# A change to a kernel

A Trainium2 kernel in raw Bass. Each change is traced through the code before it is run; then its result is given, and at the end why.

## The inputs

From the reference program:

~~~python
D_MODEL = 1024
BATCH = 1
SEQ = 256
DEPTH = 2
N_MIXERS = 2
HEAD_DIM = 64
N_HEADS = D_MODEL // HEAD_DIM
N_RWKV = (DEPTH + 1) // 2
N_MOBA = DEPTH // 2
DECAY_LORA = max(32, int(round(1.8 * D_MODEL ** 0.5 / 32)) * 32)
AAA_LORA = max(32, int(round(1.8 * D_MODEL ** 0.5 / 32)) * 32)
GATE_LORA = max(32, int(round(0.6 * D_MODEL ** 0.8 / 32)) * 32)
GN_EPS = HEAD_DIM * 1e-5
MOBA_BLOCK = 256
MOBA_TOPK = 3
Q_CHUNK = 128
ROPE_THETA = 10000.0
D_FF = -(-8 * D_MODEL // (3 * 256)) * 256
ALPHA = (2 * DEPTH) ** 0.25
BETA = (8 * DEPTH) ** -0.25
LN_EPS = 1e-5
DEPTH_2 = 1
N_MEM = 256
D_MIX = D_MODEL
ML_HEADS = 4
ML_DH = D_MIX // 2 // ML_HEADS
ML_W = ML_HEADS * ML_DH
ML_CHUNK = 64
CONV_W = 4
FX_HEADS = 8
FX_DH = (D_MIX - ML_W) // FX_HEADS
FX_W = FX_HEADS * FX_DH
Q_BLOCK = 128
X_HEADS = 4
X_DH = D_MODEL // X_HEADS
D_FF_2 = 4 * D_MODEL
EPS = 1e-6
IN_SIZES = (2 * ML_W, ML_W, ML_W, ML_HEADS, ML_HEADS, FX_W, FX_W, FX_W, FX_HEADS)
def setup_inputs(seed=0):
    out = dict(first_inputs(seed))
    for name, value in second_inputs(seed + 1).items():
        if name != "x":
            out[name + "_2"] = value
    return out
def setup_inputs(seed=0):
    import zlib
    import numpy as np
    out = dict(_drawn_inputs(seed))
    spreads = {}
    factors = {'rwkv_w1': 7.351,
     'rwkv_w2': 7.217,
     'rwkv_a0': 5.047,
     'rwkv_k_k': 7.266,
     'rwkv_k_a': 4.284,
     'rwkv_gn_g': 4.895,
     'rwkv_gn_b': 7.794,
     'ml_conv_b_2': 8.0,
     'ml_b_i_2': 64.0,
     'ml_b_f_2': 31.176,
     'fx_b_f_2': 26.648,
     'ln_x_2': 5.053,
     'ln_mem_2': 3.577}
    for name, (base, spread) in spreads.items():
        noise = np.random.default_rng([zlib.crc32(name.encode()), seed]).standard_normal(out[name].shape)
        drawn = base * np.exp(spread * noise) if base else spread * noise
        out[name] = __import__('jax').numpy.asarray(drawn.astype(out[name].dtype))
    for name, factor in factors.items():
        out[name] = (out[name] * factor).astype(out[name].dtype)
    return out
~~~

## The kernel

This version passes the check below. Parts that the changes do not touch are left out, as marked.

~~~python
from contextlib import ExitStack
import numpy as np
import concourse.bass as bass
from concourse import mybir
F32 = mybir.dt.float32
F32R = mybir.dt.float32r
ALU = mybir.AluOpType
ACT = mybir.ActivationFunctionType
AX_X = mybir.AxisListType.X
P = 128
T = 256
TT = T // P
C = 1024
KT = C // P
HD = 64
NEG = -1.0e30
SLAB = 2048
RAW = 3
WS = 3
ALPHA = (2 * 2) ** 0.25
LN_EPS = 1e-5
GN_EPS = HD * 1e-5
RMS_EPS = 1e-6
DECAY = float(np.exp(-0.5))
LORA = 64
GLORA = 160
D_FF = 2816
D_FF2 = 4096
IN_COLS = 3600
NL = 7
def constants():
    i = np.arange(P)[:, None]
    j = np.arange(P)[None, :]
    c = {}
    c["ident"] = i == j
    c["headones"] = i // HD == j // HD
    c["strict"] = i < j
    c["incl"] = i <= j
    for n in range(NL):
        s = 1 << n
        c[f"level{n}"] = (i // (2 * s) == j // (2 * s)) & (i // s < j // s)
    c["level0T"] = (i // 2 == j // 2) & (i > j)
    c["reset"] = np.broadcast_to(np.arange(2 * T)[None, :] % P != 0, (P, 2 * T))
    c["headsel"] = i // HD == np.arange(2)[None, :]
    inv = np.float32(10000.0) ** (-np.arange(0, HD, 2, dtype=np.float32) / np.float32(HD))
    ang = np.arange(T, dtype=np.float32)[:, None] * inv[None, :]
    f = np.arange(P) % (HD // 2)
    c["cos"] = np.cos(ang).T[f]
    c["sin"] = np.sin(ang).T[f]
    rot = np.zeros((P, P), np.float32)
    for m in range(P):
        if m % HD < HD // 2:
            rot[m + HD // 2, m] = -1.0
        else:
            rot[m - HD // 2, m] = 1.0
    c["rot"] = rot
    low = np.where(j <= i, 0.0, NEG)
    c["causal"] = np.concatenate([low, np.zeros((P, P)), low], axis=1)
    c["nomask"] = np.zeros((P, 2 * T))
    c["onesrow"] = np.ones((P, P))
    c["gatesel"] = np.concatenate([np.broadcast_to(i == h, (P, P)) for h in range(12)], axis=1)
    return {k: np.ascontiguousarray(v, dtype=np.float32) for k, v in c.items()}
def weight_plan():
    plan, start = [], {}
    def section(name, slabs):
        start[name] = len(plan)
        plan.extend(slabs)
    def wide(src, layer, c0, n):
        return [("wide", src, layer, 0, c0 + 256 * i) for i in range(n)]
    def tall(src, layer, n):
        return [("tall", src, layer, 2 * i, 0) for i in range(n)]
    section("rkv", [s for n in range(3) for s in wide("rwkv_w_rkv", n, 0, 4)])
    section("rwkv_o", tall("rwkv_w_o", 0, 4))
    for layer in range(2):
        slabs = []
        for j in range(D_FF // 256 + 1):
            if j < D_FF // 256:
                slabs += wide("ffn_w_in", layer, 256 * j, 1) + wide("ffn_w_in", layer, D_FF + 256 * j, 1)
            if j:
                slabs.append(("tall", "ffn_w_down", layer, 2 * (j - 1), 0))
        if layer == 1:
            section("qkv", [wide("moba_w_qkv", 0, n * C + 256 * g, 1)[0] for g in range(4) for n in range(3)])
            section("moba_o", tall("moba_w_o", 0, 4))
        section(f"ffn{layer}", slabs)
    section("ml_qk", wide("w_in_2", 0, 0, 4))
    section("ml_v", wide("w_in_2", 0, 1024, 2))
    section("ml_o", wide("w_in_2", 0, 1536, 2))
    section("fx_qk", wide("w_in_2", 0, 2056, 4))
    section("fx_v", wide("w_in_2", 0, 3080, 2))
    section("x_k", wide("w_xkv_2", 0, 0, 4))
    section("x_v", wide("w_xkv_2", 0, C, 4))
    section("mix_o", tall("w_out_2", 0, 4))
    section("x_q", wide("w_xq_2", 0, 0, 4))
    section("x_o", tall("w_xo_2", 0, 4))
    slabs = []
    for j in range(D_FF2 // 256 + 1):
        if j < D_FF2 // 256:
            slabs += wide("w_ff1_2", 0, 256 * j, 1)
        if j:
            slabs.append(("tall", "w_ff2_2", 0, 2 * (j - 1), 0))
    section("ff2", slabs)
    return plan, start
PARAMS = [("rwkv_mu", 6 * KT), ("rwkv_w0", KT), ("rwkv_a0", KT), ("rwkv_k_k", KT), ("rwkv_k_a", KT),
          ("rwkv_r_k", KT), ("ln_mix_g", 2 * KT), ("ln_mix_b", 2 * KT), ("ln_ffn_g", 2 * KT), ("ln_ffn_b", 2 * KT),
          ("ln1_2", KT), ("ln_x_2", KT), ("ln_mem_2", KT), ("ln2_2", KT), ("ml_conv_w_2", 4 * KT),
          ("ml_conv_b_2", KT), ("ml_norm_2", 4)]
PCOL = {}
for _name, _n in PARAMS:
    PCOL[_name] = sum(n for _, n in PARAMS[:len(PCOL)])
N_PARAMS = sum(n for _, n in PARAMS)
CONST_SETS = {
    "base": ["ident", "causal"],
    "rwkv": ["headones", "strict", "incl"] + [f"level{n}" for n in range(NL)] + ["level0T", "reset", "headsel"],
    "rope": ["cos", "sin", "rot"],
    "gates": ["gatesel"],
}
def const_columns(which):
    at, out = 0, {}
    table = constants()
    for name in CONST_SETS[which]:
        out[name] = (at, table[name].shape[1])
        at += table[name].shape[1]
    return out, at
def over(ap, n):
    return ap.unsqueeze(1).broadcast_to([ap.shape[0], n, ap.shape[1]])
def along(ap, n):
    return ap.unsqueeze(2).broadcast_to([ap.shape[0], ap.shape[1], n])
def build(nc, d, out, upto=99):
    plan, first = weight_plan()
    n_slabs = len(plan)
    with ExitStack() as ctx:
        def sb(name, shape, dt=F32, where=None):
            return (where or ctx).enter_context(nc.sbuf_tensor(name, shape, dt))
        def sem(name):
            return ctx.enter_context(nc.semaphore(name))
        ps = ctx.enter_context(nc.psum_tensor("ps", [P, 8, 512], F32))
        w_raw = sb("w_raw", [P, RAW, SLAB])
        w_hi = sb("w_hi", [P, WS, SLAB], F32R)
        w_lo = sb("w_lo", [P, WS, SLAB], F32R)
        x_tm = sb("x_tm", [P, TT, C])
        mix_hi = sb("mix_hi", [P, KT, T], F32R)
        mix_lo = sb("mix_lo", [P, KT, T], F32R)
        cols_b, n_b = const_columns("base")
        base_c = sb("base_c", [P, n_b])
        par = sb("par", [P, N_PARAMS])
        stats = sb("stats", [P, TT, 2, 6])
        mv = sb("mv", [P, TT, 2])
        sd = sb("sd", [P, TT])
        rstd = sb("rstd", [P, TT])
        shift = sb("shift", [P, TT])
        square = sb("square", [P, TT])
        eps_c = sb("eps_c", [P, 3])
        mx = sb("mx", [P, 8])
        sm = sb("sm", [P, 8])
        rs = sb("rs", [P, 8])
        ident = base_c[:, 0:P]
        causal = base_c[:, P:4 * P]
        with ExitStack() as a_rw:
            ar = sb("ar", [P, KT, TT, 2, P], where=a_rw)
            k_fm, r_fm = (ar[:, :, :, n, :].rearrange("p a t c -> p (a t) c") for n in range(2))
            rk_sel = sb("rk_sel", [P, KT, 2], where=a_rw)
            v_tm = sb("v_tm", [P, TT, C], where=a_rw)
            cols_r, n_r = const_columns("rwkv")
            rw_c = sb("rw_c", [P, n_r], where=a_rw)
            tanh_w = sb("tanh_w", [LORA, T], where=a_rw)
            lora_a = sb("lora_a", [LORA, T], where=a_rw)
# ... lines 167 to 222 left out
        with ExitStack() as a:
            ma_q, ma_k, ma_q2, ma_k2, rt = (sb(n, [P, 2, T], where=a) for n in
                                                  ("ma_q", "ma_k", "ma_q2", "ma_k2", "rt"))
            ma_vv = sb("ma_vv", [P, 2, TT, 256], where=a)
            ma_s = sb("ma_s", [P, 4, 3 * P], where=a)
            ma_p = sb("ma_p", [P, 4, 3 * P], where=a)
            ma_o = sb("ma_o", [P, 2, T], where=a)
            rope_c = sb("rope_c", [P, 2 * T + P], where=a)
        with ExitStack() as a:
            conv_out = sb("conv_out", [P, KT, T], where=a)
            ml_v = sb("ml_v", [P, TT, 512], where=a)
            ml_o = sb("ml_o", [P, TT, 512], where=a)
            fx_q = sb("fx_q", [P, 4, T], where=a)
            fx_k = sb("fx_k", [P, 4, T], where=a)
            fx_v = sb("fx_v", [P, TT, 512], where=a)
            se_s = sb("se_s", [P, 4, 3 * P], where=a)
            se_p = sb("se_p", [P, 4, 3 * P], where=a)
            bias = sb("bias", [P, 4, 3 * P], where=a)
            zf, za, ones_t, gi = (sb(n, [12, T], where=a) for n in ("zf", "za", "ones_t", "gi"))
            gst = sb("gst", [HD, T], where=a)
            tc = sb("tc", [P, TT, HD], where=a)
            em = sb("em", [P, 8], where=a)
            den = sb("den", [P, 8], where=a)
            ml_rs = sb("ml_rs", [P, 8], where=a)
            se_o = sb("se_o", [P, 2, T], where=a)
            ml_y = x_fm[:, 0:4, :].rearrange("p a (b c) -> p (a b) c", c=P)
            ml_sq = x_fm[:, 4:8, :].rearrange("p a (b c) -> p (a b) c", c=P)
        with ExitStack() as a:
            xq_fm = sb("xq_fm", [P, KT, T], where=a)
            cr_s = sb("cr_s", [P, 4, 512], where=a)
            cr_p = sb("cr_p", [P, 4, 512], where=a)
            cr_o = sb("cr_o", [P, 2, T], where=a)
            zero_m = sb("zero_m", [P, T], where=a)
        raw_loaded = [sem(f"raw_loaded{i}") for i in range(RAW)]
        hi_done, lo_dve, lo_pool, slab_done = sem("hi_done"), sem("lo_dve"), sem("lo_pool"), sem("slab_done")
        dve_step, act_step, pool_step = sem("dve_step"), sem("act_step"), sem("pool_step")
        consts_loaded, par_loaded, x_loaded, xt_loaded = (
            sem("consts_loaded"), sem("par_loaded"), sem("x_loaded"), [sem("xt_loaded0"), sem("xt_loaded1")])
        lora1_loaded, lora2_loaded, lora2_used = sem("lora1_loaded"), sem("lora2_loaded"), sem("lora2_used")
        out_stored = sem("out_stored")
        eps_set = sem("eps_set")
        def lo_engine(i):
            return ("dve", i // 2 + 1) if i % 2 == 0 else ("pool", i // 2 + 1)
        def wait_slab(eng, i, r=0, per=0):
            who, n = lo_engine(i)
            eng.wait_ge(lo_dve if who == "dve" else lo_pool, n + r * (per // 2))
        def wview(w, i, kind):
            v = w[:, i % WS, :]
            return v.rearrange("p (k n) -> p k n", k=8 if kind == "wide" else 2)
        pe_step = sem("pe_step")
        HEADS = [0, 2, 1, 3]
        mixed_ready = sem("mixed_ready")
        mix_hi_done, mix_lo_done = sem("mix_hi_done"), sem("mix_lo_done")
        lora1_mm, lora1_out = sem("lora1_mm"), sem("lora1_out")
        proj_taken = sem("proj_taken")
        aux_ready, aux_taken = sem("aux_ready"), sem("aux_taken")
        kk2_ready, rkr_ready, cum_ready, exp_done, prep_ready = (
            sem(n) for n in ("kk2_ready", "rkr_ready", "cum_ready", "exp_done", "prep_ready"))
        inv_ready = [sem(f"inv_ready{t}") for t in range(TT)]
        inv_taken = [sem(f"inv_taken{t}") for t in range(TT)]
        nt_taken = [sem(f"nt_taken{t}") for t in range(TT)]
        yvar_ready, ysd_ready, y_ready, rwkv_lo_done = (
            sem(n) for n in ("yvar_ready", "ysd_ready", "y_ready", "rwkv_lo_done"))
        bonus_ready = sem("bonus_ready")
        gate_lora_loaded, cprev_ready, kmod_ready, kk_ready, a_ready, ymean_ready, ysq_ready, yrs_ready = (
            sem(n) for n in ("gate_lora_loaded", "cprev_ready", "kmod_ready", "kk_ready", "a_ready", "ymean_ready",
                             "ysq_ready", "yrs_ready"))
        (A_W, A_A, A_KK, A_BON, A_BK, A_U0, A_SA0, A_ST, A_U1, A_SA1, A_Y, A_G, A_YT) = range(13)
        PREP = (A_W, A_A, A_KK, A_BON, A_BK)
        SLOTS = [(A_W,), (A_U0, A_A,), (A_SA0, A_KK,), (A_ST, A_YT,), (A_U1,), (A_SA1,), (A_Y, A_BON,), (), (A_BK, A_G,), (), (), ()]
        def slot_steps(g, slot):
            steps = [(g + 1 if k in PREP else g - 2 if k == A_YT else g - 1, k) for k in SLOTS[slot]]
            return [(n, k) for n, k in steps if 0 <= n < 4]
        def v_bank(i):
            return 2 + i % 2
        tail_steps = [(3, A_U0), (2, A_YT)] + [(3, k) for k in (A_SA0, A_ST, A_U1, A_SA1, A_Y, A_G, A_YT)]
        aux_order = [(0, k) for k in PREP] + [s for g in range(4) for i in range(12) for s in slot_steps(g, i)] + tail_steps
        aux_at = lambda g, k: aux_order.index((g, k))
        INV = 2 + 2 * (NL - 1)
        INVR = 3 + 2 * (NL - 1)
        MIXES = [("r", 0), ("k", 2), ("w", 1), ("a", 4), ("v", 3), ("g", 5)]
        stat_ready, sd_ready, xn_ready, tr_ready, xfm_ready, xhi_ready, xlo_ready, xtm_ready = (
            sem(n) for n in ("stat_ready", "sd_ready", "xn_ready", "tr_ready", "xfm_ready", "xhi_ready",
                             "xlo_ready", "xtm_ready"))
        gain_loaded = sem("gain_loaded")
        ffn_act, ffn_taken, hid_hi_done, hid_ready = (
            sem(n) for n in ("ffn_act", "ffn_taken", "hid_hi_done", "hid_ready"))
        p_taken = sem("p_taken")
        late_loaded = sem("late_loaded")
        rot_ready, rope_done, scores_ready, masked_ready, exp_ready, p_ready, pt_ready, pt_taken = (
            sem(n) for n in ("rot_ready", "rope_done", "scores_ready", "masked_ready", "exp_ready", "p_ready",
                             "pt_ready", "pt_taken"))
        o_ready, o_taken, o_lo_done = sem("o_ready"), sem("o_taken"), sem("o_lo_done")
        conv_ready, silu_ready, gate_mm, gate_abs, gate_ln, gate_rows, gate_tr, gate_cols, em_ready = (
            sem(n) for n in ("conv_ready", "silu_ready", "gate_mm", "gate_abs", "gate_ln", "gate_rows", "gate_tr",
                             "gate_cols", "em_ready"))
        row_ready, row_taken, w_ready, ml_var, ml_sd, ml_ready, ml_tr, ml_fm = (
            sem(n) for n in ("row_ready", "row_taken", "w_ready", "ml_var", "ml_sd", "ml_ready", "ml_tr", "ml_fm"))
        bank_done = sem("bank_done")
        rstd_ready, xn0_ready, xn_act, xn_dve = sem("rstd_ready"), sem("xn0_ready"), sem("xn_act"), sem("xn_dve")
        mem_loaded, final_ready = sem("mem_loaded"), sem("final_ready")
        NORMS = [
            ("mix0", ("ln_mix_g", 0), ("ln_mix_b", 0), 0, True), ("ffn0", ("ln_ffn_g", 0), ("ln_ffn_b", 0), 0, True),
            ("mix1", ("ln_mix_g", KT), ("ln_mix_b", KT), 0, True), ("ffn1", ("ln_ffn_g", KT), ("ln_ffn_b", KT), 0, True),
            ("ln1", ("ln1_2", 0), None, 2, False), ("mem", ("ln_mem_2", 0), None, 2, False),
            ("lnx", ("ln_x_2", 0), None, 2, False), ("ln2", ("ln2_2", 0), None, 2, False),
            ("final", None, None, 2, False)]
        FM_NORMS = [0, 1, 2, 4, 5, 6, 7]
        FFN = {"ffn0": (first["ffn0"], 11, 0, 2, 4), "ffn1": (first["ffn1"], 11, 11, 2, 4), "ff2": (first["ff2"], 16, 22, 6, 2)}
        FFN_PEEL = 3
        def ffn_slabs(name, j):
            s0, n = FFN[name][:2]
            w = 1 if name == "ff2" else 2
            at = s0 + (w + 1) * j - (1 if j else 0)
            return (list(range(at, at + w)) if j < n else []), (at + (w if j < n else 0) if j else None)
        P_FIRST = {"qkv": 0, "ml_qk": 12, "ml_v": 16, "ml_o": 18, "fx_qk": 20, "fx_v": 24, "x_k": 26, "x_v": 30, "x_q": 34}
        def memory_slab(n):
            return first["x_k"] + n
        U_MOBA, U_ML, U_FX, U_X = 0, 16, 20, 28
        O_MOBA, O_FX, O_X = 0, 4, 8
        O_ML = 4
        CAUSAL = [(0, 0, P), (1, P, 3 * P)]
        FULL = [(0, 0, T), (1, T, 2 * T)]
        BLOCKS = {"causal": [(0, 0, 0), (P, 1, 0), (2 * P, 1, 1)],
                  "full": [(0, 0, 0), (T, 1, 0), (P, 0, 1), (T + P, 1, 1)]}
        def pcol(name, n=0):
            return par[:, PCOL[name] + n:PCOL[name] + n + 1]
        def chain(eng, s):
            count = [0]
            def link(ins):
                count[0] += 1
                ins.then_inc(s, 1)
                eng.wait_ge(s, count[0])
            return link
        block = ctx.enter_context(nc.Block())
        @block.sync
        def _(sp):
            def load_wa(g):
                for dst, src in ((w2, d["w2"]), (a2, d["a2"])):
                    sp.dma_start(dst[:, :], src[:, 256 * g:256 * g + 256]).then_inc(lora2_loaded, 16)
            def load_g(g):
                at = slice(256 * g, 256 * g + 256)
                for dst, src in ((g2, d["g2"][0:P]), (g2b, d["g2"][P:GLORA])):
                    sp.dma_start(dst[:, :], src[:, at]).then_inc(gate_lora_loaded, 16)
                for dst, src in ((gn_g, d["gn_g"]), (gn_b, d["gn_b"])):
                    sp.dma_start(dst[:, :], src[:, at].partition_broadcast(P)).then_inc(gate_lora_loaded, 16)
            sp.dma_start(par[:, :], d["params"]).then_inc(par_loaded, 16)
            for n, k in enumerate((slice(0, KT // 2), slice(KT // 2, KT))):
                sp.dma_start(xt[:, k, :], d["xT"][:, k]).then_inc(xt_loaded[n], 16)
            def load(i, r=0, per=0):
                if i >= RAW:
                    wait_slab(sp, i - RAW, r, per)
                src = d["weights"][i + r * per] if per else d["weights"][i]
                sp.dma_start(w_raw[:, i % RAW, :], src).then_inc(raw_loaded[i % RAW], 16)
            for i in range(18):
                if i == 17:
                    sp.wait_ge(rwkv_lo_done, 4)
                load(i)
                if i == 11:
# ... lines 382 to 403 left out
        def _(act):
# ... lines 405 to 429 left out
            nc.scalar.dma_start(w1[:, :, :], d["w1"]).then_inc(lora1_loaded, 16)
            nc.scalar.dma_start(a1[:, :, :], d["a1"]).then_inc(lora1_loaded, 16)
            nc.scalar.dma_start(g1[:, :, :], d["g1"]).then_inc(lora1_loaded, 16)
# ... lines 433 to 474 left out
            def step(g, k):
# ... lines 476 to 499 left out
                else:
                    z = z.rearrange("p (a b) -> p a b", a=2)
                    if g:
                        act.wait_ge(rwkv_lo_done, g)
# ... lines 504 to 539 left out
            def after(i, r=0, per=0):
                hi(i + WS, r, per)
# ... lines 542 to 655 left out
            ffn("ffn0")
            norm(1, x_tm)
            after(first["ffn0"] + 32)
            for g in range(-1, 4):
# ... lines 660 to 667 left out
                if g >= 0:
                    for u in range(4 * g, 4 * g + 4):
                        take_pt(U_MOBA + u, ma_p, 3 * P)
                    take_o(O_MOBA + g, 3, ma_o, slice(2 * g, 2 * g + 2))
            for i in range(3):
                after(first["moba_o"] + i)
            norm(2, x_tm)
            after(first["moba_o"] + 3)
            ffn("ffn1")
            norm_tokens(3, x_tm)
            norm(4, x_tm)
            after(first["ffn1"] + 32)
# ... lines 680 to 733 left out
            take_o(O_FX, 3, se_o, slice(4, 6), O_ML + 3)
# ... lines 735 to 745 left out
            take_o(O_FX + 3, 3, se_o, slice(6, 8), O_ML + 4)
            for i in range(3):
                after(first["mix_o"] + i)
            norm(6, x_tm)
            after(first["mix_o"] + 3)
# ... lines 751 to 755 left out
            for u in range(4):
                take_o(O_X + u, u, cr_o, slice(2 * u, 2 * u + 2))
            nc.scalar.dma_start(gain[:, 0, :], d["final_g"].partition_broadcast(P)).then_inc(gain_loaded, 16)
            for i in range(3):
                after(first["x_o"] + i)
            norm(7, x_tm)
            after(first["x_o"] + 3)
# ... lines 763 to 769 left out
        def _(pool):
# ... lines 771 to 850 left out
            for q, last in enumerate((first["rwkv_o"] + 3, first["ffn0"] + 32, first["moba_o"] + 3)):
# ... lines 852 to 858 left out
        def _(dve):
# ... lines 860 to 955 left out
            def mix_out_low(g):
                dve.wait_ge(aux_taken, aux_at(g, A_YT) + 1)
                V.tensor_tensor(mix_lo[:, 2 * g:2 * g + 2, :], y_fm[:, :, :], mix_hi[:, 2 * g:2 * g + 2, :].bitcast(F32),
                                ALU.subtract).then_inc(rwkv_lo_done, 1)
# ... lines 960 to 1042 left out
            def after(i, r=0, per=0):
                lo(i + WS, r, per)
# ... lines 1045 to 1114 left out
                 .then_inc(xlo_ready, 1)
            def norm(q, *how):
                norm_tokens(q, *how)
                feature_major(q, 1)
                low_part(q, 0)
                feature_major(q, 2)
                for i in range(1, 4):
                    low_part(q, i)
            def scale_stream():
                dve.wait_ge(rstd_ready, 8)
                dve.wait_ge(gain_loaded, 128)
                for t in range(TT):
                    link(V.scalar_tensor_tensor(x_tm[:, t, :], x_tm[:, t, :], mv[:, t, 0:1], gain[:, 0, :],
                                                ALU.subtract, ALU.mult))
                    V.scalar_tensor_tensor(x_tm[:, t, :], x_tm[:, t, :], rstd[:, t:t + 1], gain[:, 1, :],
                                           ALU.mult, ALU.add).then_inc(stat_ready, 1)
            def ffn(name):
                s0, n, h0, per, rounds = FFN[name]
                slabs = per * (2 if name == "ff2" else 3)
                def step(j, r=0):
                    up, down = ffn_slabs(name, j)
                    if j < n:
                        dve.wait_ge(slab_done, up[-1] + 1 + r * slabs)
                        dve.wait_ge(ffn_act, h0 + j + 1 + r * per)
                        if h0 + j >= 2:
                            dve.wait_ge(hid_hi_done, h0 + j - 1 + r * per)
                        if name == "ff2":
                            V.scalar_tensor_tensor(hid[:, j % 2, :], ps[:, 4 + 2 * (j % 2), :], 0.0, act_f[:, j % 2, :],
                                                   ALU.max, ALU.mult).then_inc(ffn_taken, 1)
                        else:
                            V.tensor_tensor(hid[:, j % 2, :], act_f[:, j % 2, :], ps[:, 5 + 2 * (j % 2), :],
                                            ALU.mult).then_inc(ffn_taken, 1)
                        for i in up:
                            after(i, r, slabs)
                        dve.wait_ge(hid_hi_done, h0 + j + 1 + r * per)
                        V.tensor_tensor(hid_lo[:, j % 2, :], hid[:, j % 2, :], hid_hi[:, j % 2, :].bitcast(F32),
                                        ALU.subtract).then_inc(hid_ready, 1)
                    if 0 < j < n:
                        after(down, r, slabs)
                for j in range(FFN_PEEL):
                    step(j)
                with dve.Fori(0, rounds) as r:
                    for j in range(FFN_PEEL, FFN_PEEL + per):
                        step(j, r)
                for j in range(FFN_PEEL + per * rounds, n + 1):
                    step(j)
            def masked(u, s, tiles, mask):
                dve.wait_ge(scores_ready, u + 1)
                for t, c0, c1 in tiles:
                    n = 2 * (u % 4) + t
                    ins = V.tensor_tensor_reduce(out=s[:, u % 4, c0:c1], in0=ps[:, 4 + u % 4, c0:c1], in1=mask(u, t, c0, c1),
                                                 scale=1.0, scalar=-3.0e38, op0=ALU.add, op1=ALU.max,
                                                 accum_out=rs[:, n:n + 1])
                link(ins)
                n = 2 * (u % 4)
                V.tensor_scalar(mx[:, n:n + 2], rs[:, n:n + 2], -1.0, None, ALU.mult).then_inc(masked_ready, 1)
            def probs(u, s, tiles):
                dve.wait_ge(exp_ready, u + 1 - (4 if u >= U_ML else 0))
                n = 2 * (u % 4)
                link(V.reciprocal(rs[:, n:n + 2], sm[:, n:n + 2]))
                for t, c0, c1 in tiles:
                    ins = V.tensor_scalar(s[:, u % 4, c0:c1], s[:, u % 4, c0:c1], rs[:, n + t:n + t + 1], None, ALU.mult)
                ins.then_inc(p_ready, 1)
            def out_low(o, o_sb, f2):
                dve.wait_ge(o_taken, o + 1)
                V.tensor_tensor(mix_lo[:, f2, :], o_sb[:, :, :], mix_hi[:, f2, :].bitcast(F32),
                                ALU.subtract).then_inc(o_lo_done, 1)
            def causal_mask(u, t, c0, c1):
                return causal[:, c0:c1]
            after(first["rwkv_o"] + 2)
            dve.wait_ge(x_loaded, 16)
            norm(0, x_tm, ALPHA, first["rwkv_o"] + 3, 1)
            after(first["rwkv_o"] + 3)
            ffn("ffn0")
            dve.wait_ge(xtm_ready, 2)
            norm(1, x_tm, ALPHA, first["ffn0"] + 32, 2)
            after(first["ffn0"] + 32)
            dve.wait_ge(late_loaded, 80)
            cos, sin = rope_c[:, 0:T], rope_c[:, T:2 * T]
            def rope(g, n):
                src, dst, c = ((ma_q, ma_q2, HD ** -0.5), (ma_k, ma_k2, 1.0))[n]
                dve.wait_ge(rot_ready, 2 * g + n + 1)
                for m in range(2):
                    V.scalar_tensor_tensor(rt[:, m, :], ps[:, 3, T * m:T * m + T], c, sin, ALU.mult, ALU.mult)
                    ins = V.scalar_tensor_tensor(dst[:, m, :], src[:, m, :], c, cos, ALU.mult, ALU.mult)
                link(ins)
                V.tensor_tensor(dst[:, :, :], dst[:, :, :], rt[:, :, :], ALU.add).then_inc(rope_done, 1)
            for g in range(-1, 4):
                if g >= 0:
                    for u in range(4 * g, 4 * g + 4):
                        masked(U_MOBA + u, ma_s, CAUSAL, causal_mask)
                if g < 3:
                    n = first["qkv"] + 3 * (g + 1)
                    after(n)
                    rope(g + 1, 0)
                    after(n + 1)
                if g >= 0:
                    for u in range(4 * g, 4 * g + 4):
                        probs(U_MOBA + u, ma_s, CAUSAL)
                if g < 3:
                    rope(g + 1, 1)
                    after(n + 2)
                if g >= 0:
                    out_low(O_MOBA + g, ma_o, slice(2 * g, 2 * g + 2))
            for i in range(3):
                after(first["moba_o"] + i)
            dve.wait_ge(xtm_ready, 4)
            norm(2, x_tm, ALPHA, first["moba_o"] + 3, 3)
            after(first["moba_o"] + 3)
            ffn("ffn1")
            dve.wait_ge(xtm_ready, 6)
            norm_tokens(3, x_tm, ALPHA, first["ffn1"] + 32, 4)
            scale_stream()
            norm(4, x_tm)
            after(first["ffn1"] + 32)
            V.memset(conv_in[:, :, 0:3], 0.0)
            V.memset(ones_t[:, :], 1.0)
            link(V.memset(gst[:, :], 0.0))
            dve.wait_ge(late_loaded, 80)
            dve.wait_ge(gate_mm, 1)
            link(V.tensor_scalar(zf[:, :], ps[0:12, 3, 0:T], gate_bf[:, :], None, ALU.add))
            link(V.tensor_scalar(gi[0:4, :], ps[0:4, 3, T:2 * T], gate_bi[:, :], None, ALU.add))
            V.scalar_tensor_tensor(za[:, :], zf[:, :], -1.0, zf[:, :], ALU.mult, ALU.max).then_inc(gate_abs, 1)
            dve.wait_ge(gate_ln, 1)
            link(V.tensor_scalar(zf[:, :], zf[:, :], 0.0, None, ALU.min))
            link(V.tensor_tensor(zf[:, :], zf[:, :], za[:, :], ALU.subtract))
            link(V.tensor_tensor_scan(gst[0:12, :], ones_t[:, :], zf[:, :], 0.0, ALU.mult, ALU.add))
            link(V.tensor_tensor(gi[0:4, :], gi[0:4, :], gst[0:4, :], ALU.subtract))
            V.tensor_tensor_scan(gst[32:36, :], ones_t[0:4, :], gi[0:4, :], 0.0, ALU.mult, ALU.max).then_inc(gate_rows, 1)
            for j in range(4):
                after(first["ml_qk"] + j)
            dve.wait_ge(mem_loaded, 16)
            norm_tokens(5, gain)
            dve.wait_ge(p_taken, P_FIRST["ml_qk"] + 4)
            for k in range(KT):
                ins = V.tensor_scalar(conv_out[:, k, :], conv_in[:, k, 0:T], pcol("ml_conv_w_2", k), pcol("ml_conv_b_2", k),
                                      ALU.mult, ALU.add)
            link(ins)
            for n in range(1, 4):
                if n == 2:
                    for j in range(2):
                        after(first["ml_v"] + j)
                for k in range(KT):
                    ins = V.scalar_tensor_tensor(conv_out[:, k, :], conv_in[:, k, n:n + T], pcol("ml_conv_w_2", KT * n + k),
                                                 conv_out[:, k, :], ALU.mult, ALU.add)
                if n < 3:
                    link(ins)
                else:
                    ins.then_inc(conv_ready, 1)
            for i in (1, 2):
                feature_major(5, i)
# ... lines 1266 to 1315 left out
            dve.wait_ge(em_ready, 2)
            link(V.scalar_tensor_tensor(den[:, :], den[:, :], -1.0, den[:, :], ALU.mult, ALU.max))
            link(V.tensor_tensor(den[:, :], den[:, :], em[:, :], ALU.max))
            link(V.reciprocal(den[:, :], den[:, :]))
            fx_masked(0)
            dve.wait_ge(o_ready, O_ML + 2)
            for t in range(TT):
                ins = V.tensor_tensor(ml_y[:, 4 * t:4 * t + 4], ps[:, t, :].rearrange("p (h c) -> p h c", h=4),
                                      along(den[:, 4 * t:4 * t + 4], P), ALU.mult)
            link(ins)
            link(V.tensor_tensor(ml_sq, ml_y, ml_y, ALU.mult))
            V.tensor_reduce(ml_rs[:, :], ml_sq, AX_X, ALU.add).then_inc(ml_var, 1)
            fx_probs(0)
            after(memory_slab(3))
            dve.wait_ge(ml_sd, 1)
            link(V.reciprocal(ml_rs[:, :], ml_rs[:, :]))
            link(V.tensor_tensor(ml_y, ml_y, along(ml_rs[:, :], P), ALU.mult))
            V.tensor_tensor(ml_y, ml_y, ml_o[:, :, :].rearrange("p t (h c) -> p (t h) c", c=P),
                            ALU.mult).then_inc(ml_ready, 1)
            out_low(O_FX, se_o, slice(4, 6))
            rows(0, 8)
            after(memory_slab(4))
            rows(1, 9)
            after(memory_slab(5))
            for b in range(2):
                dve.wait_ge(ml_tr, b + 1)
                dve.wait_ge(o_lo_done, O_FX + 1 + b)
                for m in range(2):
                    ins = V.tensor_scalar(se_o[:, m, :], ps[:, b, T * m:T * m + T], pcol("ml_norm_2", 2 * b + m), None, ALU.mult)
                ins.then_inc(ml_fm, 1)
                out_low(O_FX + 1 + b, se_o, slice(2 * b, 2 * b + 2))
            rows(2, 10)
            after(memory_slab(6))
            rows(3, 11)
            fx_masked(1)
            fx_probs(1)
            after(memory_slab(7))
            out_low(O_FX + 3, se_o, slice(6, 8))
            for i in range(3):
                after(first["mix_o"] + i)
            norm(6, x_tm, 1.0, first["mix_o"] + 3, 5)
            after(first["mix_o"] + 3)
            for j in range(4):
                after(first["x_q"] + j)
            link(V.memset(zero_m[:, :], 0.0))
            for u in range(4):
                masked(U_X + u, cr_s, FULL, lambda w, t, c0, c1: zero_m[:, :])
            for u in range(4):
                probs(U_X + u, cr_s, FULL)
            for u in range(4):
                out_low(O_X + u, cr_o, slice(2 * u, 2 * u + 2))
            for i in range(3):
                after(first["x_o"] + i)
            norm(7, x_tm, 1.0, first["x_o"] + 3, 6)
            after(first["x_o"] + 3)
            ffn("ff2")
            norm_tokens(8, x_tm, 1.0, first["ff2"] + 31, 7)
            dve.wait_ge(gain_loaded, 16 * 9)
            for t in range(TT):
                dve.wait_ge(rstd_ready, 17 + t)
                V.scalar_tensor_tensor(xn[:, t, :], x_tm[:, t, :], rstd[:, t:t + 1], gain[:, 0, :],
                                       ALU.mult, ALU.mult).then_inc(final_ready, 1)
        @block.tensor
        def _(pe):
            def three(out, hi_l, lo_l, hi_r, lo_r, start, stop):
                nc.tensor.matmul(out, hi_l, hi_r, start=start, stop=False)
                nc.tensor.matmul(out, hi_l, lo_r, start=False, stop=False)
                return nc.tensor.matmul(out, lo_l, hi_r, start=False, stop=stop)
            def wide_fm(i, hi_x, lo_x, bank, x_first=None, x_ready=xlo_ready, part=2, r=0, per=0):
                wait_slab(pe, i, r, per)
                wh, wl = wview(w_hi, i, "wide"), wview(w_lo, i, "wide")
                for m in range(2):
                    for k in range(KT):
                        f = slice(P * m, P * m + P)
                        if x_first is not None and m == 0 and k % part == 0:
                            pe.wait_ge(x_ready, x_first + k // part + 1)
                        last = three(ps[:, bank, T * m:T * m + T], wh[:, k, f], wl[:, k, f], hi_x[:, k, :], lo_x[:, k, :],
                                     k == 0, k == KT - 1)
                last.then_inc(slab_done, 1)
            def wide_tm(i, hi_x, lo_x, bank, x_first=None):
                wait_slab(pe, i)
                wh, wl = wview(w_hi, i, "wide"), wview(w_lo, i, "wide")
                for t in range(TT):
                    for k in range(KT):
                        f = slice(P * t, P * t + P)
                        last = three(ps[:, bank, T * t:T * t + T], hi_x[:, k, f], lo_x[:, k, f], wh[:, k, :], wl[:, k, :],
                                     k == 0, k == KT - 1)
                last.then_inc(slab_done, 1)
            def tall_half(i, hi_x, lo_x, start, stop, t, base=0, r=0, per=0, signal=False):
                if t == 0:
                    wait_slab(pe, i, r, per)
                wh, wl = wview(w_hi, i, "tall"), wview(w_lo, i, "tall")
                for n in range(2):
# ... lines 1409 to 1421 left out
            def lora1(w, n, parts, q):
                pe.wait_ge(mixed_ready, q + 2)
                if n == 0:
                    pe.wait_ge(lora1_loaded, 48)
# ... lines 1426 to 1449 left out
            def step(g, k):
# ... lines 1451 to 1454 left out
                if k in (A_W, A_A):
                    pe.wait_ge(lora2_loaded, 32 * (g + 1))
# ... lines 1457 to 1585 left out
            for n, k in tail_steps:
                step(n, k)
                if n == 3 and k in (A_ST, A_U1, A_SA1, A_Y):
                    if k == A_ST:
                        pe.wait_ge(rwkv_lo_done, 3)
# ... lines 1591 to 1594 left out
            pe.wait_ge(rwkv_lo_done, 4)
# ... lines 1596 to 1612 left out
                            last.then_inc(tr_ready, 1)
            def product(section, count):
                pe.wait_ge(o_taken, count)
                for i in range(4):
                    pe.wait_ge(o_lo_done, count - 3 + i if section != "mix_o" else count - (i < 3))
                    tall(first[section] + i, mix_hi[:, 2 * i:2 * i + 2, :], mix_lo[:, 2 * i:2 * i + 2, :], i == 0, i == 3)
            def ffn(name, q):
                s0, n, h0, per, rounds = FFN[name]
                slabs = per * (2 if name == "ff2" else 3)
                def step(j, r=0):
                    up, down = ffn_slabs(name, j)
                    if j < n:
                        if h0 + j >= 2:
                            pe.wait_ge(ffn_taken, h0 + j - 1 + r * per)
                        for m, i in enumerate(up):
                            wide_fm(i, x_hi, x_lo, 4 + 2 * (j % 2) + m, 4 * FM_NORMS.index(q) if j == 0 and m == 0 else None,
                                    r=r, per=slabs)
                    if j:
                        pe.wait_ge(hid_ready, h0 + j + r * per)
                        view = lambda w: w[:, (j - 1) % 2, :].rearrange("p (k n) -> p k n", k=2)
                        tall(down, view(hid_hi), view(hid_lo), j == 1, j == n, r=r, per=slabs)
                for j in range(FFN_PEEL):
                    step(j)
                with pe.Fori(0, rounds) as r:
                    for j in range(FFN_PEEL, FFN_PEEL + per):
                        step(j, r)
                for j in range(FFN_PEEL + per * rounds, n + 1):
                    step(j)
            def project(n, i, wide, x_first=None):
                if n >= 3:
                    pe.wait_ge(p_taken, max(n - 2, P_FIRST["x_q"]) if n >= P_FIRST["x_q"] else n - 2)
                wide(i, x_hi, x_lo, n % 3, x_first)
            def p_transposes(u, s, kind):
                pe.wait_ge(p_ready, u + 1)
                for n, (c0, tq, tk) in enumerate(BLOCKS[kind]):
                    at = (0 if tk == 0 else (P if kind == "causal" else T)) + P * tq if kind == "full" else P * n
                    last = nc.tensor.transpose(ps[:, 4 + u % 4, at:at + P], s[:, u % 4, c0:c0 + P], ident)
                last.then_inc(pt_ready, 1)
            pe.wait_ge(rwkv_lo_done, 1)
            transposes(0)
            ffn("ffn0", 0)
            transposes(1)
            def rotate(g, n):
                if g == 0 and n == 0:
                    pe.wait_ge(late_loaded, 80)
                if g > 1 and n == 0:
                    pe.wait_ge(o_taken, g - 1)
                if n or g:
                    pe.wait_ge(rope_done, 2 * g + n)
                pe.wait_ge(p_taken, 3 * g + n + 1)
                mm(ps[:, 3, :], rope_c[:, 2 * T:2 * T + P], (ma_q, ma_k)[n][:, :, :].rearrange("p a b -> p (a b)"),
                   start=True, stop=True).then_inc(rot_ready, 1)
            for g in range(-1, 4):
                if g >= 0:
                    pe.wait_ge(rope_done, 2 * g + 2)
                    if g:
                        pe.wait_ge(pt_taken, 4 * g)
                    for s, h in enumerate(HEADS):
                        q, m = head(h)
                        for t, c0, c1 in CAUSAL:
                            last = mm(ps[:, 4 + s, c0:c1], ma_q2[q, m, tok(t)], ma_k2[q, m, 0:c1 - c0], start=True, stop=True)
                        last.then_inc(scores_ready, 1)
                if g < 3:
                    n = 3 * (g + 1)
                    project(n, first["qkv"] + n, wide_fm, 4 if g < 0 else None)
                    project(n + 1, first["qkv"] + n + 1, wide_fm)
                    rotate(g + 1, 0)
                    project(n + 2, first["qkv"] + n + 2, wide_tm)
                    rotate(g + 1, 1)
                if g >= 0:
                    for s in range(4):
                        p_transposes(U_MOBA + 4 * g + s, ma_s, "causal")
                    if g < 3:
                        pe.wait_ge(rope_done, 2 * g + 4)
                    for s, h in enumerate(HEADS):
                        q, m = head(h)
                        pe.wait_ge(pt_taken, 4 * g + s + 1)
# ... lines 1690 to 1693 left out
            product("moba_o", 4)
            transposes(2)
            ffn("ffn1", 2)
# ... lines 1697 to 1786 left out
            pe.wait_ge(o_taken, O_FX + 1)
# ... lines 1788 to 1798 left out
            product("mix_o", 8)
# ... lines 1800 to 1818 left out
            product("x_o", 12)
            transposes(7)
            ffn("ff2", 7)
def lay_out(inputs):
    a = {k: np.ascontiguousarray(v) for k, v in inputs.items()}
    plan, _ = weight_plan()
    slabs = np.empty((len(plan), P, SLAB), np.float32)
# ... lines 1826 to 1832 left out
    tokens = lambda x: np.ascontiguousarray(x.reshape(TT, P, C).transpose(1, 0, 2))
    features = lambda w: np.ascontiguousarray(w.reshape(-1, P, w.shape[-1]).transpose(1, 0, 2))
# ... lines 1835 to 1838 left out
    out = {
        "weights": slabs,
        "x": tokens(a["x"]),
        "xT": features(np.ascontiguousarray(a["x"][0].T)),
        "mem": tokens(a["mem_2"]),
        "params": np.ascontiguousarray(np.concatenate([cols[n] for n, _ in PARAMS], axis=1)),
# ... lines 1845 to 1849 left out
        "gate_w": features(np.concatenate([a["w_in_2"][0][:, 2052:2056], a["w_in_2"][0][:, 3592:3600],
                                           a["w_in_2"][0][:, 2048:2052]], axis=1)),
        "gate_b": np.concatenate([a["ml_b_f_2"][0], a["fx_b_f_2"][0], a["ml_b_i_2"][0]]).reshape(16, 1),
    }
    for which, names in CONST_SETS.items():
        out["const_" + which] = np.ascontiguousarray(np.concatenate([table[n] for n in names], axis=1))
    return out
def kernel(**inputs):
# ... lines 1858 to 1863 left out
    build(nc, d, out)
    r = run_bass_kernel_spmd(nc, [{"in_" + k: v for k, v in arrays.items()}], core_ids=[0])
    got = r.results[0]["out"]
    return np.ascontiguousarray(got.transpose(1, 0, 2)).reshape(1, T, C)
~~~

## The check

Each version is built for the chip and then run in the instruction-level simulator with its race detector on. The run must end, and the outputs must be finite and agree with the reference within bounds. A version can fail by a data race, a semaphore race, a deadlock, NaN or inf, wrong values, a read of memory that it has not written, or a refusal by the build. The simulator fills memory that was never written with NaN and refuses most reads of bytes that still belong to an earlier tile. The race detector takes semaphore waits and drains, with what follows from them, as order. Queue order serves between TensorE's matmuls and transposes, except in the row-tile case below; on another engine it does not order a compute instruction's write after an earlier compute instruction's read, whatever the distance. It also counts as data races, when nothing orders them, two engines on one PSUM bank and 32-partition quadrant, reads included; two matmuls from different row tiles of one tiling mode into one bank and quadrant; and two Pool instructions in which different Q7 cores both read or both write the same 16 partitions, the cores being counted from each operand's start partition. A wait on an engine's compute instruction covers its earlier compute instructions. Most reads of SBUF or PSUM bytes last written under another tensor's name are refused, padding included.

## Change 1, to the kernel above

~~~diff
--- before.py
+++ after.py
@@ -1149,7 +1149,7 @@
                         dve.wait_ge(hid_hi_done, h0 + j + 1 + r * per)
                         V.tensor_tensor(hid_lo[:, j % 2, :], hid[:, j % 2, :], hid_hi[:, j % 2, :].bitcast(F32),
                                         ALU.subtract).then_inc(hid_ready, 1)
-                    if 0 < j < n:
+                    if 0 < j < n - 1:
                         after(down, r, slabs)
                 for j in range(FFN_PEEL):
                     step(j)
@@ -1188,6 +1188,7 @@
             ffn("ffn0")
             dve.wait_ge(xtm_ready, 2)
             norm(1, x_tm, ALPHA, first["ffn0"] + 32, 2)
+            after(first["ffn0"] + 31)
             after(first["ffn0"] + 32)
             dve.wait_ge(late_loaded, 80)
             cos, sin = rope_c[:, 0:T], rope_c[:, T:2 * T]
@@ -1216,16 +1217,18 @@
                     after(n + 2)
                 if g >= 0:
                     out_low(O_MOBA + g, ma_o, slice(2 * g, 2 * g + 2))
-            for i in range(3):
+            for i in range(2):
                 after(first["moba_o"] + i)
             dve.wait_ge(xtm_ready, 4)
             norm(2, x_tm, ALPHA, first["moba_o"] + 3, 3)
-            after(first["moba_o"] + 3)
+            for i in range(2, 4):
+                after(first["moba_o"] + i)
             ffn("ffn1")
             dve.wait_ge(xtm_ready, 6)
             norm_tokens(3, x_tm, ALPHA, first["ffn1"] + 32, 4)
             scale_stream()
             norm(4, x_tm)
+            after(first["ffn1"] + 31)
             after(first["ffn1"] + 32)
             V.memset(conv_in[:, :, 0:3], 0.0)
             V.memset(ones_t[:, :], 1.0)
@@ -1351,10 +1354,11 @@
             fx_probs(1)
             after(memory_slab(7))
             out_low(O_FX + 3, se_o, slice(6, 8))
-            for i in range(3):
+            for i in range(2):
                 after(first["mix_o"] + i)
             norm(6, x_tm, 1.0, first["mix_o"] + 3, 5)
-            after(first["mix_o"] + 3)
+            for i in range(2, 4):
+                after(first["mix_o"] + i)
             for j in range(4):
                 after(first["x_q"] + j)
             link(V.memset(zero_m[:, :], 0.0))
@@ -1364,10 +1368,11 @@
                 probs(U_X + u, cr_s, FULL)
             for u in range(4):
                 out_low(O_X + u, cr_o, slice(2 * u, 2 * u + 2))
-            for i in range(3):
+            for i in range(2):
                 after(first["x_o"] + i)
             norm(7, x_tm, 1.0, first["x_o"] + 3, 6)
-            after(first["x_o"] + 3)
+            for i in range(2, 4):
+                after(first["x_o"] + i)
             ffn("ff2")
             norm_tokens(8, x_tm, 1.0, first["ff2"] + 31, 7)
             dve.wait_ge(gain_loaded, 16 * 9)
~~~

### Trace

1. The hunks in order.
- Hunk 1: in the DVE `ffn`, `if 0 < j < n:` becomes `if 0 < j < n - 1:`. It gates `after(down, r, slabs)`, so it touches w_raw, w_hi, w_lo and lo_dve.
- Hunk 2: adds `after(first["ffn0"] + 31)` behind `norm(1, ...)`.
- Hunk 3: moves `after(first["moba_o"] + 2)` behind norm(2).
- Hunk 4: adds `after(first["ffn1"] + 31)` behind norm(4).
- Hunk 5: moves `after(first["mix_o"] + 2)` behind norm(6).
- Hunk 6: moves `after(first["x_o"] + 2)` behind norm(7).

2. Slab numbers from `weight_plan`. rkv is 0..11 and rwkv_o is 12..15. ffn0 has 22 wide and 11 tall slabs, so 16..48. qkv is 49..60, moba_o 61..64, ffn1 65..97, ml_qk 98..101, ml_v 102..103, ml_o 104..105, fx_qk 106..109, fx_v 110..111, x_k 112..115, x_v 116..119, mix_o 120..123, x_q 124..127, x_o 128..131, ff2 132..163. `lo_engine(i)` gives even slabs to DVE, with lo_dve = i // 2 + 1 once slab i is split, and odd slabs to Pool. On DVE `after(i)` is `lo(i + WS, r, per)` with WS = 3, so only an odd i does DVE work. The body of `lo` is left out; its role follows from `wait_slab` and `lo_engine`.

3. Hunk 1, which j are tested. The condition reads the Python value j, not the trip number. In ffn0, FFN is (16, 11, 0, 2, 4): n = 11, per = 2, rounds = 4. Peeled steps are j = 0, 1, 2. The `Fori` body is traced with j = 3 and 4 for r = 0..3. The tail is `range(3 + 8, 12)`, that is j = 11 alone. The test against n - 1 = 10 therefore sees 1, 2, 3, 4 and 11. For 1..4 both old and new conditions hold; for 11 both fail. No emitted step has j = 10 as its Python value, so nothing is dropped for ffn0.

4. Is logical step 10 still doing its split? It is body j = 4 on trip r = 3. `ffn_slabs("ffn0", 4)` has at = 16 + 12 - 1 = 27, up = [27, 28], down = 29. `slabs` = 2 * 3 = 6. `after(29, r, 6)` is lo(32 + 6r):
- r = 0: slab 32, lo_dve 17.
- r = 2: slab 44, lo_dve 23.
- r = 3: slab 50, lo_dve 26.

So the loop still splits slab 50, as before the change.

5. Hunk 2. `after(first["ffn0"] + 31)` is after(47), which is lo(50), an even slab and thus DVE work. Slab 50 is split a second time behind norm(1), in raw slot 50 % 3 = 2 and lo slot 2. The next call, after(48), is lo(51), Pool's, and does nothing on DVE.

6. What has happened to slot 2 meanwhile? SP's `load(53)` runs `wait_slab(sp, 50)`, which is lo_dve >= 26. The first split meets it, and the DMA writes `w_raw[:, 2, :]` with slab 53. The second split on DVE reads the same bytes. Could DVE be ordered before that DMA? The load's wait is already met by the first split, so no. Could DVE be ordered after it? That would need raw_loaded[2] for slab 53 or hi_done for 53. ACT's hi(53) comes from its after(50), tied to slab 50 being finished on PE; the printed norm(1) path waits on slab 48, statistics and transposes, none of which carries slab 53's arrival. A repeated lo(50) would ask at most for slab 50's hi part. The DMA write and the DVE read are unordered.

7. A second conflict, on w_lo slot 2. After norm(1), PE runs `project` for slab 49, then slab 50 with `wait_slab(pe, 50)`, lo_dve >= 26, already met by the first split. `wide_fm` then reads `w_lo[:, 2, :]`. The DVE rewrite of that slot comes after the last low_part, which releases PE to start slab 49. Nothing makes DVE wait for PE's reads of slab 50, and nothing makes PE wait for the second write.

8. The count goes wrong as well. The second split raises lo_dve to 27, exactly what `wait_slab(52)` asks for (52 // 2 + 1 = 27). Readers of slab 52 are released before `after(n)` with n = 49 has produced lo(52). Every later even slab is one increment early, so SP can refill a raw slot before DVE has read it. All increments come from DVE in its order, so this shows as unordered memory rather than as two increments competing for one wait. A surplus on `wait_ge` starves nobody, so no hang follows from it.

9. Hunk 3. `after(63)` is lo(66), even. Does norm(2) need slab 66? It waits on slab 64 (moba_o + 3), whose split is after(61), still ahead of the norm. PE runs `product("moba_o", 4)`, then `transposes(2)`, and takes slab 66 only in ffn1. The delay closes with no cycle.

10. Hunk 4. In ffn1 the loop again keeps every call: j = 4 has down = 78, lo(81 + 6r), reaching 99 at r = 3. These are odd slabs, Pool's. The added after(96) is lo(99), also odd, so this duplicate emits nothing on DVE. The same slip is harmless here because 65 is odd, whereas ffn0 starts at 16.

11. Hunks 5 and 6. after(122) is lo(125) and after(130) is lo(133), both odd and empty on DVE. For ff2, n = 16, per = 6, rounds = 2, with tail j = 15, 16. Here j = 15 = n - 1 really is dropped: down = 132 + 30 = 162, giving lo(165), beyond the last slab 163 and odd. Nothing is lost.

12. Weighing. The condition in hunk 1 does not remove logical step 10 of ffn0, since the dynamic loop covers it under j = 4, while hunk 2 adds slab 50's split once more. The first unordered pair is met right after norm(1): DMA of slab 53 into raw slot 2 against DVE's second read, with DVE's rewrite of w_lo slot 2 against PE's reads beside it. It does not depend on timing, because no wait joins the two sides. Wrong low parts would follow later as wrong values, but the race comes first. The forecast is a data race.

Verdict before the run: it fails with a data race (chance of passing: 3 in 100).

### Result

The version failed with a data race.

~~~text
RaceCondition: Single-core race (core 0)
READ(w_raw) without proper synchronization with prior op WRITE(w_raw) that updates raw_loaded2 to 288, but this READ only waited on raw_loaded2 >= 272. The prior op is SDMA packets on HWDGE queue of SP (qSPDynamicHW) engines 0,1,2,3,4,5,6,7,8,9,10,11,12,13,14,15 (#81 on engine 0).
Prior Instruction I-190 :  SP DMACopy out=[dt.float32@w_raw_set+4096:[[6144, 128], [1, 2048]], R64[SP_bcreg0_lo:SP_bcreg0_hi]] in=[dt.float32@in_weights_set:R[SP_tmp_188][[2048, 128], [1, 2048]], R64[SP_bcreg0_lo:SP_bcreg0_hi]] queue=qSPDynamicHW mode=Copy oob_is_err=True cce_op=AluOpType.bypass single_packet=False ant_dge_precooked=True  update:S[raw_loaded2]+=16
Current Instruction I-2597 : DVE TensorTensor wait:S[hi_done]>=51 out=[dt.float32r@w_lo_set+4096:[[6144, 128], [1, 2048]]] in=[dt.float32@w_raw_set+4096:[[6144, 128], [1, 2048]], dt.float32@w_hi_set+4096:[[6144, 128], [1, 2048]]] op=AluOpType.subtract  update:S[lo_dve]++1
~~~

## Trying a fix

Steps 4 to 6 found it. I-2597 is the second `lo(50)`: `hi_done` 51, `raw_loaded2` 272, the slot's 17th load. I-190 loads slab 53, the 18th, to 288. `if 0 < j < n - 1` never tests 10, so the repair tried here, which keeps the deferral, makes that step static.

~~~diff
--- before.py
+++ after.py
@@ -1154,4 +1154,6 @@
                 for j in range(FFN_PEEL):
                     step(j)
+                if name != "ff2":
+                    rounds -= 1
                 with dve.Fori(0, rounds) as r:
                     for j in range(FFN_PEEL, FFN_PEEL + per):
~~~

On DVE, ffn0 and ffn1 now loop over steps 3 to 8 and emit 9, 10 and 11 statically, so the condition drops step 10 and each deferred call stands once. `lo_dve` reaches 26 only behind norm(1), which needs slab 48, not 50. Static steps reach the same counts and slots, since 6 slabs keep slot and parity. The remaining risk is a left-out line that needs slab 50 or 66 during a norm, which seems small. Chance of passing: 88 in 100.

The patched version passed the check.

The pass confirms that the DVE no longer splits slab 50 twice, and that its later split suits the other engines. The patched version was not run on a chip. The patch cures the fault and keeps the deferral. A static step 10 is needed only for the deferral: leaving out the added `after(first["ffn0"] + 31)` would also leave a single split of slab 50, in its old place. It gives up one trip of the DVE loop in ffn0 and ffn1, emitted as code instead. In ffn1 the deferred call does no DVE work. The moba_o, mix_o and x_o hunks were not tested alone.

## Why change 1 failed

The rule that decides comes from the code and the message: a slab is split once, and its lo count permits the refill of its raw slot. The Trainium skill's page "DMA: Bandwidth & Descriptors" adds that only the full completion count shows that data has landed. Before the change the only split of slab 50 came ahead of the load that it released.

A chip would be harmed: the second split can subtract slab 50's high part from slab 53's data, and the surplus increment releases later slabs early. Wrong values there are likely, not run.

The trace in hindsight. The forecast was right; steps 3 to 6 decided it and hold. Two details are false, neither of which changes the forecast. Step 7 says that the last low_part releases PE to start slab 49, but `wide_fm` with `x_first` 4 waits for xlo_ready >= 5 at k = 0, which the first low_part of norm(1) gives. Step 1 counts six hunks where the diff has five, its third holding both the moba_o and the ffn1 edits. Steps 2 and 6 leaned on the left-out body of `lo`; the message's waits settle both. Step 7's w_lo conflict with PE and step 8's early count are not named by the message and remain likely; the patched version has neither, since slab 50 is split once, behind norm(1).

To carry over. When a condition on the step index changes in code traced once inside `Fori`, evaluate it on the Python index values actually traced, not on j + r * per. Then list every slab each moved or added `after` call splits, checking that each appears exactly once.
